# A change to a kernel

A Trainium2 kernel in raw Bass. Each change is traced through the code before it is run; then its result is given, and at the end why.

## The inputs

From the reference program:

~~~python
D_MODEL = 1024
BATCH = 1
SEQ = 512
DEPTH = 2
GRID_W = 64
CTX_LEN = 256
ROPE_THETA = 10000.0
Q_BLOCK = 128
EPS = 1e-6
CHUNK = 128
A_GROUPS = 4
A_GROUP_DIM = D_MODEL // 8
D_A = A_GROUPS * A_GROUP_DIM
B_HEADS = 8
B_KV_HEADS = 2
B_HEAD_DIM = 128
EV_A_END = 2 * D_A
EV_Q_END = EV_A_END + B_HEADS * B_HEAD_DIM
EV_K_END = EV_Q_END + B_KV_HEADS * B_HEAD_DIM
EV_IN = EV_K_END + B_KV_HEADS * B_HEAD_DIM
EV_OUT = D_A + B_HEADS * B_HEAD_DIM
D_C = D_MODEL // 2
CONV_W = 31
MLA_HEADS = 8
MLA_NOPE = 128
MLA_ROPE = 64
MLA_V = 128
Q_LORA = D_MODEL // 2
KV_LORA = D_MODEL // 4
OD_C_END = 2 * D_C
OD_Q_END = OD_C_END + Q_LORA
OD_IN = OD_Q_END + KV_LORA + MLA_ROPE
OD_OUT = D_C + MLA_HEADS * MLA_V
D_FF = 2816
FFN_CONV_W = 3
kernel_name = "hybrid_gmlp_gqa_conformer_mla_convffn_dit"
_drawn_inputs = setup_inputs
def setup_inputs(seed: int = 0) -> dict:
    key = jax.random.key(seed)
    ks = iter(jax.random.split(key, 40))
    ne, no = (DEPTH + 1) // 2, DEPTH // 2
    def nrm(shape, scale):
        return jax.random.normal(next(ks), shape, jnp.float32) * scale
    def gain(shape):
        return 1.0 + nrm(shape, 0.05)
    return dict(
        x=nrm((BATCH, SEQ, D_MODEL), 1.0),
        c=nrm((BATCH, D_MODEL), 1.0),
        ctx=nrm((BATCH, CTX_LEN, D_MODEL), 1.0),
        c_ctx=nrm((D_MODEL,), 1.0),
        mod_w=nrm((DEPTH, D_MODEL, 6 * D_MODEL), 0.5 * D_MODEL ** -0.5),
        mod_b=nrm((DEPTH, 6 * D_MODEL), 0.02),
        norm_g=gain((DEPTH, 4, D_MODEL)),
        ffn_w_in=nrm((DEPTH, D_MODEL, 2 * D_FF), D_MODEL ** -0.5),
        ffn_conv_w=nrm((DEPTH, FFN_CONV_W, D_FF), FFN_CONV_W ** -0.5),
        ffn_conv_b=nrm((DEPTH, D_FF), 0.02),
        ffn_w_out=nrm((DEPTH, D_FF, D_MODEL), D_FF ** -0.5),
        ev_w_in=nrm((ne, D_MODEL, EV_IN), D_MODEL ** -0.5),
        ev_a_ln=jnp.stack([gain((ne, D_A)), nrm((ne, D_A), 0.02)], axis=1),
        ev_w_s=nrm((ne, A_GROUPS, CHUNK, CHUNK), CHUNK ** -0.5),
        ev_b_s=1.0 + nrm((ne, A_GROUPS, CHUNK), 0.1),
        ev_qk_g=gain((ne, 2, B_HEAD_DIM)),
        ev_w_out=nrm((ne, EV_OUT, D_MODEL), EV_OUT ** -0.5),
        od_w_in=nrm((no, D_MODEL, OD_IN), D_MODEL ** -0.5),
        od_conv_w=nrm((no, CONV_W, D_C), CONV_W ** -0.5),
        od_conv_b=nrm((no, D_C), 0.02),
        od_c_ln=jnp.stack([gain((no, D_C)), nrm((no, D_C), 0.02)], axis=1),
        od_g_cq=gain((no, Q_LORA)),
        od_g_ckv=gain((no, KV_LORA)),
        od_w_uq=nrm((no, Q_LORA, MLA_HEADS * (MLA_NOPE + MLA_ROPE)), Q_LORA ** -0.5),
        od_w_ukv=nrm((no, KV_LORA, MLA_HEADS * (MLA_NOPE + MLA_V)), KV_LORA ** -0.5),
        od_w_out=nrm((no, OD_OUT, D_MODEL), OD_OUT ** -0.5),
    )
def setup_inputs(seed=0):
    import zlib
    import numpy as np
    out = dict(_drawn_inputs(seed))
    spreads = {}
    factors = {'ffn_conv_b': 7.616,
     'ev_b_s': 2.799,
     'ev_qk_g': 8.0,
     'od_conv_b': 56.976,
     'od_g_cq': 8.0,
     'od_g_ckv': 6.766,
     'od_conv_w': 3.437,
     'od_c_ln': 4.201}
    for name, (base, spread) in spreads.items():
        noise = np.random.default_rng([zlib.crc32(name.encode()), seed]).standard_normal(out[name].shape)
        drawn = base * np.exp(spread * noise) if base else spread * noise
        out[name] = jnp.asarray(drawn.astype(out[name].dtype))
    for name, factor in factors.items():
        out[name] = (out[name] * factor).astype(out[name].dtype)
    return out
~~~

## The kernel

This version passes the check below. Parts that the changes do not touch are left out, as marked.

~~~python
from contextlib import ExitStack
import numpy as np
import concourse.bass as bass
from concourse import mybir
P = 128
F32 = mybir.dt.float32
F32R = mybir.dt.float32r
ALU = mybir.AluOpType
ACT = mybir.ActivationFunctionType
AX_X = mybir.AxisListType.X
D = 1024
KD = D // P
LAT, CTX = 512, 256
TOK = LAT + CTX
LT, NT = LAT // P, TOK // P
# ... lines 16 to 18 left out
SLOT = 2048
# ... lines 20 to 22 left out
EV0 = 0
EVO0 = EV0 + N_EVZ
# ... lines 25 to 27 left out
UQ0 = OD0 + N_ODZ
UKV0 = UQ0 + N_UQ
ODO0 = UKV0 + N_UKV
F11 = ODO0 + N_OUT
F21 = F11 + N_FF1
NSLOT = F21 + N_FF2
# ... lines 34 to 40 stand in the diff
FF_UNITS = {2 + 3 * c + i: (24 + 8 * c + 3 * i, 24 + 8 * c + min(3 * i + 3, 8)) for c in range(3) for i in range(3)}
FF_UNITS.update({11 + i: (48 + 4 * i, 52 + 4 * i) for i in range(8)})
def build(nc, x, ctx, cvec, wpack, modw, modu, modb, normg, ffcw, rope_ev, rope_od, qkg, aln, wsT, bs,
          odcw, odcln, gcq, gckv, out):
    es = ExitStack()
    with es:
# ... lines 47 to 49 left out
        def sem(name):
            return es.enter_context(nc.semaphore(name))
        R_X, R_HT, R_A = 0, 24 * KIB, 72 * KIB
        R_RAW, R_WH, R_WL, R_MOD, R_GM, R_C = (138 * KIB, 154 * KIB, 170 * KIB, 186 * KIB, 194 * KIB, 202 * KIB)
        X = at("X", R_X, [P, NT, D])
        HT = at("HT", R_HT, [P, TOK // 256, 2, KD, 256], F32R)
        w_raw = [at(f"w_raw{i}", R_RAW + i * 8 * KIB, [P, SLOT]) for i in range(2)]
        w_hi = [at(f"w_hi{i}", R_WH + i * 8 * KIB, [P, SLOT], F32R) for i in range(2)]
        w_lo = [at(f"w_lo{i}", R_WL + i * 8 * KIB, [P, SLOT], F32R) for i in range(2)]
        m_raw = [at(f"m_raw{i}", off, [P, D]) for i, off in
                 enumerate((R_MOD, R_MOD + 4 * KIB, R_A + 8 * KIB, R_A + 54 * KIB, R_HT, R_HT + 4 * KIB, R_HT + 8 * KIB))]
        m_row = at("m_row", R_GM + 6 * KIB, [P, 512])
        c_rows = [[at(f"c_rows{i}{j}", off, [P, D]) for j, off in enumerate(pair)] for i, pair in
                  enumerate(((R_A, R_A + 4 * KIB), (R_HT + 12 * KIB, R_A + 60 * KIB), (R_A + 58 * KIB, R_A + 62 * KIB)))]
# ... lines 64 to 73 left out
        ident = const("ident", [P, P])
        ones = const("ones", [P, P])
        modc = const("modc", [P, 2, MODT, 2])
        modb_sb = const("modb_sb", [P, 2, MODT])
        ng = const("ng", [P, 2, 4, KD])
        cw = const("cw", [P, 2, JF, 4])
        sT = const("sT", [P, KD, 2])
        s32 = const("s32", [P, KD, 32])
        sel = const("sel", [P, 2])
        prescale = const("prescale", [P, KD, 2])
# ... lines 84 to 101 left out
        mod_raw = [at(f"mod_raw{i}", R_A + (33 + 8 * i) * KIB, [P, 4, 512]) for i in range(4)]
# ... lines 103 to 173 left out
        gate_rows = {st: nc.dram_tensor(f"gate_rows_{st}", (2, D), F32).ap() for st in ("evo", "ffo0", "odo", "ffo1")}
        PS = es.enter_context(nc.psum_tensor("PS", [P, 8, 512], F32))
        MODBANK, SELBANK = 6, 7
        def ps2(b, n):
            return PS[:, b:b + 2, :].rearrange("p a b -> p (a b)")[:, 0:n]
        landed = [sem(f"landed{i}") for i in range(2)]
# ... lines 180 to 186 stand in the diff
            return 1 if tiles == LT else 2
        NORMS = {"pre1": NT, "pre2": NT, "pre3": LT}
        OUTS = {"evo": (12, NT), "ffo0": (JF, NT), "odo": (12, LT), "ffo1": (JF, LT)}
        def adds(stage, what):
            if stage in NORMS:
                n = KD * NORMS[stage] // 2
# ... lines 193 to 199 left out
        def S(stage, what):
            name = {id(NORMS): "pre", id(OUTS): "out"}.get(id(family(stage)), stage)
            if (name, what) not in sems:
                sems[(name, what)] = sem(f"{name}_{what}")
            return sems[(name, what)]
        def since(stage, what):
            stages = family(stage)
            return sum(adds(other, what) for other in list(stages)[:list(stages).index(stage)])
# ... lines 208 to 211 left out
        def round_hi(act, n, i=None, step=2):
            r, more = n % 2, (0 if i is None else i)
            act.wait_ge(landed[r], (more * (step // 2) + (n // 2 + 1)) * 16)
            if n >= 2:
                act.wait_ge(w_used, more * step + (n - 1))
            nc.scalar.activation(w_hi[r][:, :], w_raw[r][:, :], ACT.Copy).then_inc(wh_ready, 1)
        def take_lo(dve, n, i=None, step=2):
            r, more = n % 2, (0 if i is None else i)
            dve.wait_ge(wh_ready, more * step + (n + 1))
            nc.vector.tensor_tensor(w_lo[r][:, :], w_raw[r][:, :], w_hi[r][:, :].bitcast(F32),
                                    ALU.subtract).then_inc(wl_ready, 1)
        def weights(pe, n, i=None, step=2):
            pe.wait_ge(wl_ready, (0 if i is None else i) * step + (n + 1))
        def split_mm(outs, wh, wl, xs, start, stop, slot_done=False, parts_done=None):
            last = None
            for i, (o, (xh, _)) in enumerate(zip(outs, xs)):
# ... lines 228 to 230 left out
            for i, (o, (_, xl)) in enumerate(zip(outs, xs)):
# ... lines 232 to 237 left out
        def feature_slot(ns, n, tok, between=lambda step: None, pair=2, bank=None, slot_done=False):
            b, r = 3 * (ns % 2) if bank is None else bank, n % 2
            last = None
            for mt in range(pair):
                for k in range(KD):
# ... lines 243 to 249 left out
                    last = split_mm(outs, w_hi[r][:, cols], w_lo[r][:, cols], xs, k == 0, k == KD - 1,
                                    slot_done and mt == 0 and k == 0)
            return last
        def wide(n, t, k, bank=None, w=512, slot_done=False):
            r, o, wc = n % 2, PS[:, t if bank is None else bank, 0:w], slice(k % 4 * w, k % 4 * w + w)
            xh, xl = (HT[:, t // 2, w, k, t % 2 * P:t % 2 * P + P] for w in range(2))
            mm = nc.tensor.matmul(o, xh, w_hi[r][:, wc], start=k == 0, stop=False)
            if slot_done:
                mm.then_inc(w_used, 1)
            nc.tensor.matmul(o, xh, w_lo[r][:, wc], start=False, stop=False)
            return nc.tensor.matmul(o, xl, w_hi[r][:, wc], start=False, stop=k == KD - 1)
        def w_load(sp, n, i=None):
            r, more = n % 2, (0 if i is None else i)
            if n >= 2:
                sp.wait_ge(wl_ready, more * 2 + (n - 1))
            src = wpack[n] if i is None else wpack[bass.ds(i * 2 + n, 1)].rearrange("a p c -> (a p) c")
            sp.dma_start(w_raw[r][:, :], src).then_inc(landed[r], 16)
# ... lines 267 to 274 left out
            return 0 if c < EV_CHUNKS else (1 if c == EV_CHUNKS else 2)
        def c_load(sp, phase):
            if phase == 0:
                sp.wait_ge(c_moved, 32)
            for g in range(2):
                sp.dma_start(c_rows[phase][g][:, :], c_scratch[g:g + 1].to_broadcast([P, D])).then_inc(c_moved, 16)
# ... lines 281 to 313 stand in the diff
            layer, m = CHUNKS[c]
            sets, raw = 2 if layer == 0 or m < 2 else 1, m_raw[m_buffer(u)][:, :]
            if u in (0, EV_CHUNKS * KD, (EV_CHUNKS + 1) * KD):
                dve.wait_ge(c_moved, 32 + 32 * (c_phase(c) + 1))
            dve.wait_ge(m_landed[u % 3], 16 * (u // 3 + 1))
            for g in range(sets):
                nc.vector.scalar_tensor_tensor(out=raw if g == sets - 1 else ps2(m_banks(c)[0], D), in0=raw, scalar=1.0,
                                               in1=c_rows[c_phase(c)][g][:, :], op0=ALU.mult, op1=ALU.mult,
                                               accum_out=modc[:, layer, m * KD + b, g:g + 1])
            dve.drain().then_inc(m_done, 1)
            if b == KD - 1:
                cols = modc[:, layer, m * KD:(m + 1) * KD, 0:sets]
                nc.vector.tensor_tensor(cols, cols, modb_sb[:, layer, m * KD:(m + 1) * KD].unsqueeze(2)
                                        .to_broadcast([P, KD, sets]), ALU.add).then_inc(m_evac, 1)
# ... lines 328 to 339 left out
        def prenorm_gain(dve, layer, which):
            o = 3 * which
            nc.vector.scalar_tensor_tensor(
                out=prescale[:, :, :], in0=modc[:, layer, (o + 1) * KD:(o + 2) * KD, :], scalar=1.0,
                in1=ng[:, layer, 2 * which, :].unsqueeze(2).to_broadcast([P, KD, 2]), op0=ALU.add, op1=ALU.mult)
        def pre_mean(dve, st, t):
            dve.wait_ge(S(st, "ssq"), since(st, "ssq") + t + 1)
            nc.vector.tensor_scalar(rstd[:, 8 + t:9 + t], ssq[:, 16 + t:17 + t], 1.0 / D, EPS, ALU.mult, ALU.add)\
# ... lines 348 to 352 left out
        def pre_affine(dve, st, layer, which, i0, i1):
            for i in range(i0, i1):
                g, k = divmod(i, KD)
                if st != "pre3" or not 4 <= i < KD:
# ... lines 357 to 361 left out
                    nc.vector.tensor_scalar(pre_tmps[st][i % 6][:, :], PS[:, pre_bank(st, i), 0:256],
                                            prescale[:, k, g // 2:g // 2 + 1],
# ... lines 364 to 385 left out
        def pre_affine_high(act, st, layer, which, i0, i1):
            for i in range(i0, i1):
# ... lines 388 to 395 left out
                nc.scalar.activation(HT[:, 0, 0, i, :], pre_tmps[st][i % 6][:, :], ACT.Copy).then_inc(S(st, "hi"), 1)
# ... lines 397 to 449 left out
        def out_pe(pe, st, n0, kt, tiles, before=None, norm=None, chunk=None):
# ... lines 451 to 515 left out
        def part_lo(dve, st, q, kt, tiles, A):
            dve.wait_ge(S(st, "a_hi"), since(st, "a_hi") + q + 1)
            low = a_low(st, q)[:, 0:tiles * P] if q < kt else A_low[st][:, a_tile(st, q, kt), :]
            nc.vector.tensor_tensor(low, A[:, a_tile(st, q, kt), :], a_high(st, q, kt)[:, 0:tiles * P].bitcast(F32),
                                    ALU.subtract).then_inc(S(st, "a_lo"), 1)
# ... lines 521 to 528 left out
        def out_act(act, st, n0, kt, tiles, A, before=None, early=False, beside=lambda q: None):
# ... lines 530 to 563 left out
        def out_then_norm_act(act, square, st, sp, tiles, n_next, mid=lambda: None):
# ... lines 565 to 604 left out
        def out_dve(dve, st, n0, kt, tiles, A, layer, which, before=None, chunk=None, early=False, beside=lambda q: None):
# ... lines 606 to 609 left out
            def mean(t):
                nc.vector.tensor_scalar(rstd[:, t:t + 1], ssq[:, 2 * t + 1:2 * t + 2], ssq[:, 2 * t:2 * t + 1],
                                        1.0 / D, ALU.add, ALU.mult).then_inc(S(st, "mean"), 1)
# ... lines 613 to 643 left out
            def update(t):
# ... lines 645 to 647 left out
                nc.vector.scalar_tensor_tensor(out=xt, in0=O_both[st][t][:, :, 0:512], scalar=rstd[:, t:t + 1], in1=xt,
                                               op0=ALU.mult, op1=ALU.add).then_inc(S(st, "x"), 1)
# ... lines 650 to 675 left out
        def out_then_norm_dve(dve, gated, update, sp, layer, which, tiles, n_next, mid=lambda: None):
# ... lines 677 to 821 left out
        def q_transpose(pe, u):
            h, t, w, nk, k0 = units(False)[u]
# ... lines 824 to 828 left out
        def q_copy(act, st, odd, U, u):
            h, t, w, nk, k0 = U[u]
# ... lines 831 to 837 left out
            nc.scalar.activation(dst[u % 2][:, 0:w * P], src, ACT.Copy).then_inc(S(st, "qT"), 1)
        def q_low(dve, u):
            dve.wait_ge(S("eva", "qT"), u + 1)
            n = units(False)[u][2] * P
            nc.vector.tensor_tensor(qTl[u % 2][:, 0:n], PS[:, 6, 0:n], qTh[u % 2][:, 0:n].bitcast(F32),
                                    ALU.subtract).then_inc(S("eva", "qTl"), 1)
        def attn_pe(pe, st, odd, U, lead=lambda: None, extra=lambda u: None):
            PT, Pb = (PTo, Pod) if odd else (PTe, Pe)
            def scores(u):
                h, t, w, nk, k0 = U[u]
# ... lines 848 to 913 left out
        def attn_act(act, st, odd, U, scale, extra=lambda u: None, values=lambda tiles: None):
# ... lines 915 to 931 left out
            for u, (h, t, w, nk, k0) in enumerate(U):
# ... lines 933 to 937 left out
                nc.scalar.activation(PT[u % 2][:, 0:w * nk * P], ps2(4, w * nk * P), ACT.Copy).then_inc(S(st, "pT"), 1)
# ... lines 939 to 979 left out
        def attn_pool(pool, st, U, extra):
            def q_low(u):
                h, t, w, nk, k0 = U[u]
                pool.wait_ge(S(st, "qT"), u + 1)
                nc.gpsimd.tensor_tensor(qNl[u % 2][:, :], QTn[:, h, t * P:(t + 1) * P], qNh[u % 2][:, :].bitcast(F32),
                                        ALU.subtract).then_inc(S(st, "qTl"), 1)
# ... lines 986 to 991 left out
        def rotate(dve, x0, x1, cs, sn, tA, tB):
# ... lines 993 to 997 left out
            nc.vector.tensor_tensor(x0, x0, tA, ALU.subtract)
            nc.vector.tensor_tensor(x1, x1, tB, ALU.add)
            dve.drain()
        block = es.enter_context(nc.Block())
        CLN = 22
# ... lines 1003 to 1008 left out
        def piece_of(h, part):
            return list(PIECES.values()).index((h, part))
# ... lines 1011 to 1016 left out
        @block.sync
        def _(sp):
            load_const(sp, "c", sT[:, :, :], cvec)
            for half, group in enumerate(("x", "x2")):
                load_const(sp, group, X[:, 2 * half:2 * half + 2, :],
# ... lines 1022 to 1038 stand in the diff
                sp.dma_start(c_scratch[g].rearrange("(k p) -> p k", p=P), sT[:, :, g], allow_slow_non_contiguous=True)\
                    .then_inc(c_moved, 16)
            m_load(sp, 0)
            m_load(sp, 1)
            sp.wait_ge(S("st0", "tr"), 12)
            m_load(sp, 2)
            c_load(sp, 0)
            for k in range(1, N_EVZ):
                w_load(sp, EV0 + 2 + k)
# ... lines 1048 to 1050 left out
            w_load(sp, EVO0 + 2)
# ... lines 1052 to 1055 left out
            w_load(sp, EVO0 + 3)
            for u in range(3, 5):
                m_load(sp, EV_CHUNKS * KD + u)
            w_load(sp, EVO0 + 4)
            for u in range(5, 7):
                m_load(sp, EV_CHUNKS * KD + u)
            w_load(sp, EVO0 + 5)
            m_load(sp, EV_CHUNKS * KD + 7)
            for n in range(F10, F10 + 2):
                w_load(sp, n)
# ... lines 1066 to 1071 left out
            for k in range(JF - 2):
                w_load(sp, F10 + 2 + k)
# ... lines 1074 to 1078 left out
            with sp.Fori(0, (ODO0 + 1 - n) // 2) as i:
                for u in range(2):
                    w_load(sp, n + u, i)
            sp.wait_ge(S("od", "o"), len(units(True)))
            n = ODO0 + 1
            with sp.Fori(0, (NSLOT - n) // 2) as i:
                for u in range(2):
                    w_load(sp, n + u, i)
            if (NSLOT - n) % 2:
                w_load(sp, NSLOT - 1)
# ... lines 1089 to 1093 left out
        def _(pool):
            nc.gpsimd.memset(ident[:, :], 0.0)
            nc.gpsimd.memset(ones[:, :], 1.0)
            nc.gpsimd.memset(halfneg[:, :], -0.5)
            nc.gpsimd.memset(modc[:, 1, 2 * KD:MODT, :], 0.0)
            pool.drain()
            nc.gpsimd.affine_select(out=ident[:, :], in_=ident[:, :], compare_op=ALU.not_equal, fill=1.0,
                                    base=0, pattern=[[-1, P]], channel_multiplier=1).then_inc(S("init", "ident"), 1)
            for t in range(NT):
# ... lines 1103 to 1108 stand in the diff
                    power(pool, "evz", rstd[:, MEANS[(qk + 1) // 2]], count=(qk + 1) // 2 + 1)
                pool.wait_ge(S("evz", "xn"), qk + 1)
                if qk == ROPES - 1:
                    power(pool, "vln", lnmv[:, :, 1])
                pairs = [qk_head(qk, hh)[:, 0:LT, :].rearrange("p t (i two) -> p t i two", two=2) for hh in range(2)]
                cs, sn = csn[:, 0, :, :], csn[:, 1, :, :]
# ... lines 1115 to 1122 left out
                for hh in range(2):
                    x0, x1 = pairs[hh][:, :, :, 0], pairs[hh][:, :, :, 1]
                    nc.gpsimd.tensor_tensor(x0, x0, tA[:, hh], ALU.subtract)
                    nc.gpsimd.tensor_tensor(x1, x1, tB[:, hh], ALU.add)
# ... lines 1127 to 1138 left out
            for t in range(LT):
                pool.wait_ge(S("odu", "rope"), t + 1)
                nc.gpsimd.tensor_copy(QRD[:, t, :, :].rearrange("p h (d c) -> p h d c", d=2),
                                      QR[:, t, :].rearrange("p (h c) -> p h c", c=64).unsqueeze(2)
                                      .to_broadcast([P, HEADS, 2, 64])).then_inc(S("odu", "dup"), 1)
            pool.wait_ge(S("odk", "krhi"), 1)
            for i, (a, e) in enumerate(((0, 512), (512, TOK))):
                nc.gpsimd.tensor_tensor(KRl[0:64, a:e], KRT[0:64, a:e], KRh[i][0:64, :].bitcast(F32), ALU.subtract)
            nc.gpsimd.memset(KRl[64:P, :].bitcast(F32), 0.0)
            pool.drain().then_inc(S("odk", "kr"), 1)
            def channel_sums(u):
                if u == CLN - 3:
                    pool.wait_ge(S("cln", "conv"), 1)
                    nc.gpsimd.tensor_tensor(mu[:, :], cat_od[:, 8, :], cat_od[:, 9, :], ALU.add)
                if u in (CLN - 2, CLN - 1):
                    pool.drain()
                    add = nc.gpsimd.tensor_tensor(mu[:, :], mu[:, :], cat_od[:, u + 12 - CLN, :], ALU.add)
                    if u == CLN - 1:
                        add.then_inc(S("cln", "added"), 1)
                if u in (CLN + 4, CLN + 5, CLN + 6):
# ... lines 1159 to 1161 left out
                    add = nc.gpsimd.tensor_tensor(sqs[0][:, :], sqs[0][:, :], sqs[j][:, :], ALU.add)
                    if j == 3:
                        add.then_inc(S("cln", "added"), 1)
# ... lines 1165 to 1169 left out
        def _(act):
            load_const(act, "mod", modb_sb[:, :, :], modb)
            load_const(act, "mod", ng[:, :, :, :], normg)
# ... lines 1173 to 1181 left out
            nc.scalar.activation(s32[:, :, 0:2], sT[:, :, :], ACT.Copy).then_inc(S("init", "silu"), 1)
            def x_square(t):
                nc.scalar.activation(junk[:, :], X[:, t, :], ACT.Square, accum_out=ssq[:, t:t + 1])\
                    .then_inc(S("st0", "ssq"), 1)
                act.drain()
            def turned(e):
                act.wait_ge(S("st0", "tr"), e + 1)
                nc.scalar.activation(xT[:, e // 4, 1, e % 4 * 2:e % 4 * 2 + 2, :],
                                     PS[:, e % 6, :].rearrange("p (k c) -> p k c", k=2), ACT.Copy)\
                    .then_inc(S("st0", "xT_act"), 1)
            for t in range(NT):
# ... lines 1193 to 1206 stand in the diff
                if k == 3:
                    round_hi(act, EV0 + 1)
            load_const(act, "ev", csn[:, :, :, :], rope_ev)
            load_const(act, "ev", qkgb[:, :, :], qkg)
            load_const(act, "ev", bsb[:, :], bs)
            load_const(act, "ev", ws_sb[:, :], wsT)
            for s in range(1, N_EVZ):
                round_hi(act, EV0 + s + 1)
                b = 3 * (s % 2)
                p = s // 2
                if s % 2 and p < 3:
                    for t in range(NT):
# ... lines 1219 to 1224 left out
                        if p == 0:
                            nc.scalar.activation(Kt[:, t, :], PS[:, t, 0:256], ACT.Copy)
                            last = nc.scalar.activation(V32[:, t, :], PS[:, t, 256:512], ACT.Copy)
                        else:
                            last = nc.scalar.activation(Zq[:, t, (p - 1) * 512:p * 512], PS[:, t, :], ACT.Copy)
# ... lines 1230 to 1237 left out
                if s == 9:
                    for g in range(2):
                        act.wait_ge(S("gate", "ktr"), g + 1)
                        nc.scalar.activation(KTh[:, g, :], ps2(6 if g == 0 else 0, TOK), ACT.Copy)\
# ... lines 1242 to 1244 left out
                if s in (8, 9):
                    act.wait_ge(w_used, EV0 + s + 1)
# ... lines 1247 to 1268 left out
            def cq_hi(k):
                act.wait_ge(S("odn", "tr"), k + 1)
                dst, g = (cqh[:, k, :], gq[:, k:k + 1]) if k < 4 else (ckh[:, k - 4, :], gkv[:, k - 4:k - 3])
                nc.scalar.activation(dst, latent_bank(k), ACT.Copy, scale=g).then_inc(S("odn", "hi"), 1)
            for s in range(N_ODZ):
# ... lines 1274 to 1282 left out
                if s == 4:
                    for t in range(LT):
# ... lines 1285 to 1287 left out
                        nc.scalar.activation(zq[:, t, :], PS[:, ZQ_BANKS[t], :], ACT.Copy).then_inc(S("odz", "copy"), 1)
# ... lines 1289 to 1301 left out
            def rope_out(t):
                act.wait_ge(S("odu", "rmm"), t + 1)
                nc.scalar.activation(QR[:, t, :], PS[:, t, :], ACT.Copy).then_inc(S("odu", "qr"), 1)
# ... lines 1305 to 1310 left out
            def query_out(h):
                act.wait_ge(S("odu", "qmm"), h + 1)
                nc.scalar.activation(QTn[:, h, :], PS[:, h % 4, :], ACT.Copy).then_inc(S("odu", "q"), 1)
# ... lines 1314 to 1319 left out
            for p in range(HEADS):
# ... lines 1321 to 1326 left out
                nc.scalar.activation(QS[h // 4][:, h % 4, :], PS[:, 4 + p % 4, :], ACT.Copy).then_inc(S("odu", "qshi"), 1)
            def keys_hi(q):
                act.wait_ge(S("odk", "kmm"), q + 1)
                nc.scalar.activation(KNh[:, q % 4, :], ps2(2 * (q % 2), TOK), ACT.Copy).then_inc(S("odk", "khi"), 1)
            for q in range(4):
                keys_hi(q)
                if q == 1:
                    act.wait_ge(wl_ready, UKV0 + 2)
                    nc.scalar.activation(KRh[0][:, :], KRT[:, 0:512], ACT.Copy)
                    nc.scalar.activation(KRh[1][:, :], KRT[:, 512:TOK], ACT.Copy).then_inc(S("odk", "krhi"), 1)
            def values_out(tiles):
                for t in tiles:
                    act.wait_ge(S("odk", "vmm"), t + 1)
                    nc.scalar.activation(Vod[:, t, 0:512], PS[:, 4 + t % 4, :], ACT.Copy).then_inc(S("odk", "v"), 1)
            def beside_units(u):
                if u == 0:
                    round_hi(act, ODO0)
                if u - 1 in PIECES:
                    h, part = PIECES[u - 1]
                    act.wait_ge(S("odk", "pmm"), piece_of(h, part) + 1)
                    if h is None:
                        nc.scalar.activation(Vod[:, part, 512:1024], PS[:, 6, :], ACT.Copy).then_inc(S("odk", "piece"), 1)
                    else:
                        a, e = part * 512, 512 + part * 256
                        nc.scalar.activation(KNh[:, h - 4, a:e], PS[:, 6, 0:e - a], ACT.Copy).then_inc(S("odk", "khi"), 1)
# ... lines 1352 to 1375 left out
        def _(pe):
            pe.wait_ge(S("init", "silu"), 1)
            pe.wait_ge(S("init", "zero_sel"), 2)
            def x_transposes(e):
                g = e // 4
                if e % 4 == 0:
                    pe.wait_ge(S("st0", "xn"), 2 * g + 2)
                if e >= 6:
                    mine = X_BY_ACT if e - 6 in X_BY_ACT else X_BY_DVE
                    pe.wait_ge(S("st0", "xT_act" if mine == X_BY_ACT else "xT_dve"), mine.index(e - 6) + 1)
                for k in range(2):
                    for t in range(2):
                        last = nc.tensor.transpose(PS[:, e % 6, k * 256 + t * P:k * 256 + t * P + P],
# ... lines 1389 to 1422 stand in the diff
                wide(EV0 + 1, t, 6)
                last = wide(EV0 + 1, t, 7)
                last.then_inc(S("evz", "acc"), 1)
            def key_turn(g):
                if g == 0:
                    pe.wait_ge(m_evac, EV_CHUNKS)
                else:
                    pe.wait_ge(S("evz", "u"), 1)
                for t in range(NT):
                    last = nc.tensor.transpose(ps2(6 if g == 0 else 0, TOK)[:, t * P:(t + 1) * P], Kt[:, t, g * P:(g + 1) * P],
                                               ident[:, :])
# ... lines 1434 to 1444 left out
            for s in range(2, N_EVZ):
                n, p = EV0 + s, s // 2
# ... lines 1447 to 1648 left out
        def _(dve):
            nc.vector.memset(s32[:, :, :], 0.0).then_inc(S("init", "zero_sel"), 1)
            dve.wait_ge(S("init", "ident"), 1)
            nc.vector.reduce_max(sel[:, :], ident[:, :].rearrange("p (g c) -> p c g", c=32)[:, 0:2, :], AX_X)\
                .then_inc(S("init", "zero_sel"), 1)
            const_ready(dve, "mod", 2)
            def x_mean(t):
                dve.wait_ge(S("st0", "ssq"), t + 1)
                nc.vector.tensor_scalar(rstd[:, t:t + 1], ssq[:, t:t + 1], 1.0 / D, EPS, ALU.mult, ALU.add)\
                    .then_inc(S("st0", "mean"), 1)
            def x_norm(t):
                dve.wait_ge(S("st0", "rstd"), t + 1)
                nc.vector.tensor_scalar(xn0[:, t, :], X[:, t, :], rstd[:, t:t + 1], None, ALU.mult)\
                    .then_inc(S("st0", "xn"), 1)
            def turned(e):
                dve.wait_ge(S("st0", "tr"), e + 1)
                nc.vector.tensor_copy(xT[:, e // 4, 1, e % 4 * 2:e % 4 * 2 + 2, :],
                                      PS[:, e % 6, :].rearrange("p (k c) -> p k c", k=2))\
                    .then_inc(S("st0", "xT_dve"), 1)
            def x_affine(k):
                tmp = tmp0[k % 3][:, :].rearrange("p (g c) -> p g c", g=3)
                if k == 0:
                    dve.drain()
                    dve.wait_ge(S("st0", "xT_act"), X_BY_ACT.index(8) + 1)
                if k == 4:
                    dve.wait_ge(S("st0", "xT_act"), X_BY_ACT.index(10) + 1)
                if k >= 3:
                    dve.wait_ge(S("st0", "hi"), k - 2)
                for g0, g1, which in ((0, 2, 0), (2, 3, 1)):
                    last = nc.vector.tensor_scalar(tmp[:, g0:g1, :], xT[:, g0:g1, 1, k, :],
                                                   prescale[:, k, which:which + 1], modc[:, 0, k, which:which + 1],
                                                   ALU.mult, ALU.add)
                last.then_inc(S("st0", "aff"), 1)
            def x_low(k):
                dve.wait_ge(S("st0", "hi"), k + 1)
                nc.vector.tensor_tensor(HT[:, :, 1, k, :], tmp0[k % 3][:, :].rearrange("p (g c) -> p g c", g=3),
                                        HT[:, :, 0, k, :].bitcast(F32), ALU.subtract).then_inc(S("st0", "lo"), 1)
# ... lines 1686 to 1726 stand in the diff
                dve.wait_ge(S("evz", "rstd"), p + 1)
                for qk in ((0,), (1, 2), (3, 4))[p]:
                    c0, step = head_cols(qk)
                    for t in range(NT):
                        for hh in range(2):
                            z, c = qk_head(qk, hh)[:, t, :], c0 + step * t + hh
# ... lines 1733 to 1736 left out
            for s in range(1, N_EVZ):
                if s == 9:
                    for g in (1, 0):
                        dve.wait_ge(S("gate", "kT"), g + 1)
                        nc.vector.tensor_tensor(KTl[:, g, :], ps2(6 if g == 0 else 0, TOK), KTh[:, g, :].bitcast(F32),
                                                ALU.subtract).then_inc(S("gate", "kTl"), 1)
                if s < 9:
                    take_lo(dve, EV0 + s + 1)
                if s in (2, 4, 6):
                    p = s // 2 - 1
                    dve.wait_ge(S("evz", "ssq"), p + 1)
                    nc.vector.tensor_scalar(rstd[:, MEANS[p]], ssq[:, MEANS[p]], 1.0 / P, EPS, ALU.mult, ALU.add)\
# ... lines 1749 to 1753 left out
                if s == 8:
# ... lines 1755 to 1761 left out
                    nc.vector.tensor_scalar(lnmv[:, :, 1], lnmv[:, :, 1], 1.0, EPS, ALU.mult, ALU.add)\
# ... lines 1763 to 1765 left out
                    for step in range(3):
                        for t in range(NT):
                            if step == 0:
                                nc.vector.tensor_scalar(Zv[:, t, :], Zv[:, t, :], lnmv[:, t, 0:1], lnmv[:, t, 1:2],
                                                        ALU.subtract, ALU.mult)
                            else:
                                last = nc.vector.tensor_tensor(Zv[:, t, :], Zv[:, t, :], alnb[:, step - 1, :],
                                                               ALU.mult if step == 1 else ALU.add)
# ... lines 1774 to 1811 left out
            def low(k):
# ... lines 1813 to 1815 left out
                nc.vector.scalar_tensor_tensor(out=lo, in0=latent_bank(k), scalar=g, in1=hi.bitcast(F32), op0=ALU.mult,
                                               op1=ALU.subtract).then_inc(S("odn", "lo"), 1)
# ... lines 1818 to 1875 left out
            def rope_lo(p):
# ... lines 1877 to 1879 left out
                nc.vector.tensor_tensor(qs, PS[64:P, 4 + p % 4, :], qs.bitcast(F32), ALU.subtract)                    .then_inc(S("odu", "qs"), 1)
# ... lines 1881 to 1897 left out
            def beside_units(u):
                if u == 1:
                    take_lo(dve, ODO0)
                if u - 1 in PIECES and PIECES[u - 1][0] is not None:
# ... lines 1902 to 1904 left out
                    nc.vector.tensor_tensor(KNl[:, h - 4, a:e], PS[:, 6, 0:e - a], KNh[:, h - 4, a:e].bitcast(F32),
                                            ALU.subtract).then_inc(S("odk", "piece"), 1)
# ... lines 1907 to 1952 left out
def _slots_in(w, groups):
    out = []
    for cols in groups:
        s = np.zeros((P, KD, 256), w.dtype)
        s[:, :, :len(cols)] = w[:, cols].reshape(KD, P, len(cols)).transpose(1, 0, 2)
        out.append(s.reshape(P, SLOT))
    return out
def _slots_out(w):
# ... lines 1961 to 1963 left out
    for h in range(2):
        t = np.zeros((per * 4, P, 512), w.dtype)
        t[per * 4 - kt:] = w[:, h * 512:h * 512 + 512].reshape(kt, P, 512)
        out += [t[4 * i:4 * i + 4].transpose(1, 0, 2).reshape(P, SLOT) for i in range(per)]
    return out
def _k_cols(w, cols):
    kt = w.shape[0] // P
    out = np.zeros((P, SLOT), w.dtype)
    out[:, :kt * len(cols)] = w[:, cols].reshape(kt, P, len(cols)).transpose(1, 0, 2).reshape(P, kt * len(cols))
    return out
def _rope(d_rot):
    n = d_rot // 4
    freq = np.float32(10000.0) ** (-np.arange(n, dtype=np.float32) / np.float32(n))
    row = np.repeat(np.arange(LAT // 64, dtype=np.float32), 64)
    col = np.tile(np.arange(64, dtype=np.float32), LAT // 64)
    ang = np.concatenate([row[:, None] * freq, col[:, None] * freq], -1).astype(np.float32)
    cs = np.stack([np.cos(ang), np.sin(ang)]).astype(np.float32)
    return np.ascontiguousarray(cs.reshape(2, LT, P, d_rot // 2).transpose(2, 0, 1, 3))
def kernel(x, c, ctx, c_ctx, mod_w, mod_b, norm_g, ffn_w_in, ffn_conv_w, ffn_conv_b, ffn_w_out,
# ... lines 1983 to 1986 left out
    def cols(a):
        a = np.asarray(a)
        return np.ascontiguousarray(np.moveaxis(a.reshape(*a.shape[:-1], -1, P), -1, 0))
    def spread(a):
        return np.ascontiguousarray(np.broadcast_to(np.asarray(a)[None], (P, *a.shape)))
# ... lines 1992 to 1997 stand in the diff
    slots += _slots_in(ev, [r(0, 256), r(256, 512)])
    slots += _slots_out(np.concatenate([np.asarray(ev_w_out[0])[512:], np.asarray(ev_w_out[0])[:512]]))
    def ffn(layer):
        w = np.asarray(ffn_w_in[layer])
        return _slots_in(w, [np.concatenate([r(P * j, P * j + P), r(FF + P * j, FF + P * j + P)]) for j in range(JF)]) \
            + _slots_out(np.asarray(ffn_w_out[layer]))
    slots += ffn(0)
    conv = _slots_in(od, [np.concatenate([r(P * j, P * j + P), r(512 + P * j, 512 + P * j + P)]) for j in range(4)])
# ... lines 2006 to 2008 left out
    uq, ukv = np.asarray(od_w_uq[0]), np.asarray(od_w_ukv[0])
    slots += [_k_cols(uq, np.concatenate([r(192 * h + P, 192 * h + 192) for h in range(HEADS)]))]
    slots += [_k_cols(uq, np.concatenate([r(192 * h, 192 * h + P) for h in range(4 * s, 4 * s + 4)])) for s in range(2)]
    slots += [_k_cols(ukv, np.concatenate([r(256 * h, 256 * h + P) for h in range(4 * s, 4 * s + 4)]
                                          + [r(256 * h + P, 256 * h + 256) for h in range(4 * s, 4 * s + 4)]))
              for s in range(2)]
    slots += _slots_out(np.concatenate([np.asarray(od_w_out[0])[512:], np.asarray(od_w_out[0])[:512]]))
    slots += ffn(1)
    cvec = np.stack([np.asarray(c)[0], np.asarray(c_ctx)]).reshape(2, KD, P).transpose(2, 1, 0)
    ffc = np.concatenate([np.asarray(ffn_conv_w), np.asarray(ffn_conv_b)[:, None]], 1)
    occ = np.concatenate([np.asarray(od_conv_w)[0], np.asarray(od_conv_b)], 0)
    arrays = dict(
        x=np.asarray(x)[0], ctx=np.asarray(ctx)[0], cvec=cvec, wpack=np.stack(slots), modw=mw, modu=mu,
        modb=cols(mod_b), normg=cols(norm_g),
        ffcw=cols(ffc).transpose(0, 1, 3, 2), rope_ev=_rope(128), rope_od=_rope(64),
        qkg=spread(np.asarray(ev_qk_g)[0]), aln=spread(np.asarray(ev_a_ln)[0]),
        wsT=np.asarray(ev_w_s)[0].transpose(2, 0, 1).reshape(P, 512),
        bs=spread(np.asarray(ev_b_s)[0].reshape(512)),
        odcw=cols(occ).transpose(0, 2, 1), odcln=cols(np.asarray(od_c_ln)[0]).transpose(0, 2, 1),
        gcq=cols(np.asarray(od_g_cq)[0]), gckv=cols(np.asarray(od_g_ckv)[0]),
    )
    arrays = {k: np.ascontiguousarray(v) for k, v in arrays.items()}
# ... lines 2031 to 2035 left out
    return got.results[0]["out"].reshape(1, LAT, D)
~~~

## The check

Each version is built for the chip and then run in the instruction-level simulator with its race detector on. The run must end, and the outputs must be finite and agree with the reference within bounds. A version can fail by a data race, a semaphore race, a deadlock, NaN or inf, wrong values, a read of memory that it has not written, or a refusal by the build. The simulator fills memory that was never written with NaN and refuses most reads of bytes that still belong to an earlier tile.

## Change 1, to the kernel above

~~~diff
--- before.py
+++ after.py
@@ -34,7 +34,8 @@
 MODT = 6 * KD
 CHUNKS = [(0, 2), (0, 3), (0, 4), (0, 5)] + [(1, m) for m in range(6)]
 EV_CHUNKS = 2
-X_BY_ACT, X_BY_DVE = (0, 1, 2, 4, 6, 8, 10), (3, 5, 7, 9, 11)
+X_BY_ACT, X_BY_DVE = (0, 2, 4, 6, 8, 7, 10), (1, 3, 5, 9, 11)
+FIRST_MODS = ((0, 1), (1, 1), (2, 2), (4, 2), (6, 2))
 PAIRS = 4
 EV_UNITS = {1: (0, 3), 2: (3, 6), 3: (6, 8), 4: (8, 10), 5: (10, 13), 6: (13, 16)}
 OUT_UNITS = {3 + 2 * i: 16 + i for i in range(8)}
@@ -180,7 +181,7 @@
         wh_ready, wl_ready, w_used = sem("wh_ready"), sem("wl_ready"), sem("w_used")
         m_landed = [sem(f"m_landed{i}") for i in range(3)]
         m_done, m_evac, c_moved = sem("m_done"), sem("m_evac"), sem("c_moved")
-        mod_landed = [sem(f"mod_landed{i}") for i in range(4)]
+        mod_landed = [sem(f"mod_landed{i}") for i in range(len(FIRST_MODS))]
         stored = sem("stored")
         sems = {}
         def gate_sets(tiles):
@@ -281,33 +282,37 @@
         def m_banks(c):
             return (4, 5) if c == EV_CHUNKS else (MODBANK, SELBANK)
         def mod_products(pe, c):
-            pe.wait_ge(mod_landed[c], 32)
+            k0, nk = FIRST_MODS[c]
+            pe.wait_ge(mod_landed[c], 16 * nk)
             for i in range(2):
                 for g in range(4):
-                    last = nc.tensor.matmul(PS[32 * g:32 * g + 32, MODBANK, :], s32[:, 4 * i + g, :],
-                                            mod_raw[(2 * c + i) % 4][:, g, :], start=i == 0, stop=i == 1,
-                                            tile_position=(0, 32 * g))
+                    raw = mod_raw[k0 % 4 + i][:, g, :] if nk == 2 else \
+                        mod_raw[k0][:, 2 * i + g // 2, g % 2 * 256:g % 2 * 256 + 256]
+                    last = nc.tensor.matmul(PS[32 * g:32 * g + 32, MODBANK, 0:256 * nk], s32[:, 4 * i + g, :], raw,
+                                            start=i == 0, stop=i == 1, tile_position=(0, 32 * g))
             last.then_inc(S("st0", "mod"), 1)
         def mod_turn(pe, c):
             pe.wait_ge(S("st0", "row"), c + 1)
-            for j in range(4):
+            for j in range(2 * FIRST_MODS[c][1]):
                 last = nc.tensor.matmul(PS[:, SELBANK, 384 + 2 * j:386 + 2 * j], m_row[:, j * P:(j + 1) * P], sel[:, :],
                                         start=True, stop=True)
             last.then_inc(S("st0", "turn"), 1)
         def mod_rows(dve, c):
+            w = 256 * FIRST_MODS[c][1]
             dve.wait_ge(S("st0", "mod"), c + 1)
-            nc.vector.tensor_copy(m_row[:, :], PS[:, MODBANK, :]).then_inc(S("st0", "row"), 1)
+            nc.vector.tensor_copy(m_row[:, 0:w], PS[:, MODBANK, 0:w]).then_inc(S("st0", "row"), 1)
         def mod_columns(dve, c):
+            k0, nk = FIRST_MODS[c]
             dve.wait_ge(S("st0", "turn"), c + 1)
             nc.vector.tensor_tensor(
-                modc[:, 0, 0:16, :].rearrange("p (m k) s -> p m k s", m=2)[:, :, 2 * c:2 * c + 2, :],
-                PS[:, SELBANK, 384:392].rearrange("p (m k s) -> p m k s", m=2, k=2),
-                modb_sb[:, 0, 0:16].rearrange("p (m k) -> p m k", m=2)[:, :, 2 * c:2 * c + 2].unsqueeze(3)
-                .to_broadcast([P, 2, 2, 2]), ALU.add)
+                modc[:, 0, 0:16, :].rearrange("p (m k) s -> p m k s", m=2)[:, :, k0:k0 + nk, :],
+                PS[:, SELBANK, 384:384 + 4 * nk].rearrange("p (m k s) -> p m k s", m=2, k=nk),
+                modb_sb[:, 0, 0:16].rearrange("p (m k) -> p m k", m=2)[:, :, k0:k0 + nk].unsqueeze(3)
+                .to_broadcast([P, 2, nk, 2]), ALU.add)
             dve.drain()
             nc.vector.scalar_tensor_tensor(
-                out=prescale[:, 2 * c:2 * c + 2, :], in0=modc[:, 0, KD + 2 * c:KD + 2 * c + 2, :], scalar=1.0,
-                in1=ng[:, 0, 0, 2 * c:2 * c + 2].unsqueeze(2).to_broadcast([P, 2, 2]), op0=ALU.add, op1=ALU.mult)
+                out=prescale[:, k0:k0 + nk, :], in0=modc[:, 0, KD + k0:KD + k0 + nk, :], scalar=1.0,
+                in1=ng[:, 0, 0, k0:k0 + nk].unsqueeze(2).to_broadcast([P, nk, 2]), op0=ALU.add, op1=ALU.mult)
             dve.drain()
         def m_unit(dve, u):
             c, b = divmod(u, KD)
@@ -1022,17 +1027,19 @@
                            x.rearrange("(t p) d -> p t d", p=P)[:, 2 * half:2 * half + 2, :])
             load_const(sp, "xc", X[:, LT:NT, :], ctx.rearrange("(t p) d -> p t d", p=P))
             def mod_load(i):
+                c = i if i < 2 else i // 2 + 1
                 if i >= 4:
-                    sp.wait_ge(S("st0", "mod"), i // 2 - 1)
-                sp.dma_start(mod_raw[i % 4][:, :, :].rearrange("p k c -> p (k c)"), modw[i]).then_inc(mod_landed[i // 2], 16)
+                    sp.wait_ge(S("st0", "mod"), (1, 2, 3, 3)[i - 4])
+                sp.dma_start(mod_raw[i % 4][:, :, :].rearrange("p k c -> p (k c)"), modw[i]).then_inc(mod_landed[c], 16)
             mod_load(0)
+            sp.dma_start(w_raw[0][:, 0:512], wpack[EV0][:, 0:512]).then_inc(S("st0", "wraw"), 16)
             mod_load(1)
-            w_load(sp, EV0)
-            for i in range(2, 6):
+            sp.dma_start(w_raw[0][:, 512:], wpack[EV0][:, 512:]).then_inc(landed[0], 16)
+            mod_load(2)
+            mod_load(3)
+            w_load(sp, EV0 + 1)
+            for i in range(4, 8):
                 mod_load(i)
-            w_load(sp, EV0 + 1)
-            mod_load(6)
-            mod_load(7)
             w_load(sp, EV0 + 2)
             sp.wait_ge(S("init", "silu"), 1)
             for g in range(2):
@@ -1103,6 +1110,9 @@
                 pool.wait_ge(S("st0", "mean"), t + 1)
                 nc.gpsimd.tensor_tensor(rstd[:, t:t + 1], rstd[:, t:t + 1], halfneg[:, 0:1], ALU.pow)\
                     .then_inc(S("st0", "rstd"), 1)
+            for i, (a, e) in enumerate(((0, 512), (512, 1024))):
+                pool.wait_ge(S("st0", "whi"), i + 1)
+                nc.gpsimd.tensor_tensor(w_lo[0][:, a:e], w_raw[0][:, a:e], w_hi[0][:, a:e].bitcast(F32), ALU.subtract)                    .then_inc(S("st0", "wlo"), 1)
             const_ready(pool, "ev", 4)
             for qk in range(ROPES):
                 if qk in (0, 1, 3):
@@ -1193,14 +1203,18 @@
                 if t % 2 == 0:
                     const_ready(act, ("x", "x2", "xc")[t // 2], 1)
                 x_square(t)
-            for e in X_BY_ACT[:-1]:
+            for e in X_BY_ACT[:5]:
                 turned(e)
-            act.wait_ge(landed[0], 16)
+            act.wait_ge(S("st0", "wraw"), 16)
             nc.scalar.activation(w_hi[0][:, 0:512], w_raw[0][:, 0:512], ACT.Copy).then_inc(S("st0", "whi"), 1)
-            turned(X_BY_ACT[-1])
+            turned(X_BY_ACT[5])
             for k in range(KD):
+                if k == 1:
+                    turned(X_BY_ACT[6])
+                    act.wait_ge(landed[0], 16)
+                    nc.scalar.activation(w_hi[0][:, 512:1024], w_raw[0][:, 512:1024], ACT.Copy).then_inc(S("st0", "whi"), 1)
                 if k == 2:
-                    nc.scalar.activation(w_hi[0][:, 512:], w_raw[0][:, 512:], ACT.Copy).then_inc(wh_ready, 1)
+                    nc.scalar.activation(w_hi[0][:, 1024:], w_raw[0][:, 1024:], ACT.Copy).then_inc(wh_ready, 1)
                 act.wait_ge(S("st0", "aff"), k + 1)
                 nc.scalar.activation(HT[:, :, 0, k, :], tmp0[k % 3][:, :].rearrange("p (g c) -> p g c", g=3), ACT.Copy)\
                     .then_inc(S("st0", "hi"), 1)
@@ -1389,34 +1403,36 @@
                                                    xn0[:, 2 * g + t, (e % 4 * 2 + k) * P:(e % 4 * 2 + k + 1) * P],
                                                    ident[:, :])
                 last.then_inc(S("st0", "tr"), 1)
+            for e in range(60):
+                nc.tensor.transpose(PS[:, SELBANK, 0:P], ident[:, :], ident[:, :])
             for e in range(8):
                 x_transposes(e)
             mod_products(pe, 0)
             x_transposes(8)
-            x_transposes(9)
             mod_turn(pe, 0)
-            x_transposes(10)
-            x_transposes(11)
+            for e in range(9, 12):
+                x_transposes(e)
             mod_products(pe, 1)
             def low_ready(k):
                 pe.wait_ge(S("st0", "lo"), k + 1)
             for k in range(6):
-                if k in (1, 4):
+                if k < 2:
+                    pe.wait_ge(S("st0", "wlo"), k + 1)
+                if k in (2, 4):
                     weights(pe, EV0 + k // 4)
-                if k == 0:
-                    pe.wait_ge(S("st0", "wlo"), 1)
-                    pe.wait_ge(S("st0", "xT_act"), len(X_BY_ACT))
                 low_ready(k)
                 for t in range(NT):
-                    if k == 0 and t == NT - 1:
-                        pe.wait_ge(S("st0", "xT_dve"), len(X_BY_DVE))
+                    if k == 0:
+                        by_act = 6 + t in X_BY_ACT
+                        pe.wait_ge(S("st0", "xT_act" if by_act else "xT_dve"),
+                                   (X_BY_ACT if by_act else X_BY_DVE).index(6 + t) + 1)
                     last = wide(EV0 + k // 4, t, k)
+                    if t == 0 and k in (0, 1, 3, 5):
+                        mod_turn(pe, (k + 3) // 2)
                 if k == 3:
                     last.then_inc(w_used, 1)
                 if k in (0, 2, 4):
-                    mod_turn(pe, k // 2 + 1)
-                if k in (1, 3):
-                    mod_products(pe, (k + 3) // 2)
+                    mod_products(pe, k // 2 + 2)
             low_ready(6)
             low_ready(7)
             for t in range(NT):
@@ -1686,41 +1702,39 @@
             x_mean(0)
             x_mean(1)
             x_norm(0)
+            x_norm(1)
             x_mean(2)
-            x_norm(1)
             x_mean(3)
             x_norm(2)
             x_norm(3)
+            turned(1)
             x_mean(4)
+            turned(3)
             x_mean(5)
             x_norm(4)
             x_norm(5)
-            for e in (3, 5, 7):
-                turned(e)
             mod_rows(dve, 0)
+            turned(5)
+            mod_columns(dve, 0)
+            x_affine(0)
+            mod_rows(dve, 1)
+            x_low(0)
             turned(9)
-            dve.wait_ge(S("st0", "whi"), 1)
-            nc.vector.tensor_tensor(w_lo[0][:, 0:512], w_raw[0][:, 0:512], w_hi[0][:, 0:512].bitcast(F32), ALU.subtract)\
-                .then_inc(S("st0", "wlo"), 1)
-            mod_columns(dve, 0)
-            for c in range(4):
+            mod_columns(dve, 1)
+            x_affine(1)
+            turned(11)
+            x_low(1)
+            dve.wait_ge(wh_ready, EV0 + 1)
+            nc.vector.tensor_tensor(w_lo[0][:, 1024:], w_raw[0][:, 1024:], w_hi[0][:, 1024:].bitcast(F32), ALU.subtract)                .then_inc(wl_ready, 1)
+            for c in range(1, 4):
+                mod_rows(dve, c + 1)
+                mod_columns(dve, c + 1)
                 x_affine(2 * c)
                 x_affine(2 * c + 1)
                 x_low(2 * c)
-                if c == 0:
-                    turned(11)
-                    x_low(1)
-                    dve.wait_ge(wh_ready, EV0 + 1)
-                    nc.vector.tensor_tensor(w_lo[0][:, 512:], w_raw[0][:, 512:], w_hi[0][:, 512:].bitcast(F32), ALU.subtract)\
-                        .then_inc(wl_ready, 1)
-                if c < 3:
-                    mod_rows(dve, c + 1)
-                if c > 0:
-                    x_low(2 * c + 1)
+                x_low(2 * c + 1)
                 if c == 1:
                     take_lo(dve, EV0 + 1)
-                if c < 3:
-                    mod_columns(dve, c + 1)
             const_ready(dve, "ev", 4)
             dve.wait_ge(S("init", "silu"), 1)
             def head_norms(p):
@@ -1992,6 +2006,8 @@
     ev, od = np.asarray(ev_w_in[0]), np.asarray(od_w_in[0])
     r = np.arange
     mw = np.asarray(mod_w)[0, :, :SLOT].reshape(2, 4, P, 2, 4, 256).transpose(4, 0, 2, 1, 3, 5).reshape(8, P, SLOT)
+    single = np.asarray(mod_w)[0, :, :SLOT].reshape(KD, P, 2, KD, P)[:, :, :, :2].transpose(3, 1, 0, 2, 4).reshape(2, P, SLOT)
+    mw = np.concatenate([single, mw[2:]])
     mu = np.concatenate([np.asarray(mod_w)[layer, :, m * D:(m + 1) * D].T.reshape(KD, P, D) for layer, m in CHUNKS])
     slots = [_k_cols(ev[512 * h:512 * h + 512], cols) for cols in (r(2048, 2560), r(1024, 1536), r(1536, 2048), r(512, 1024))
              for h in range(2)]
~~~

### Trace

1. The diff in order:
- Constants: `X_BY_ACT` and `X_BY_DVE` exchange turns 1 and 7, and `FIRST_MODS` has five entries (k0, nk).
- Semaphores: `mod_landed` grows from 4 to 5.
- `mod_products`, `mod_turn`, `mod_rows`, `mod_columns`: widths follow nk. They touch banks 6 and 7, `m_row`, `modc` and `prescale`.
- SP: `mod_load` gets new waits. Slot EV0 arrives as two DMAs, columns 0:512 on `wraw` and 512:2048 on `landed[0]`.
- Pool: it computes `w_lo[0]` columns 0:512 and 512:1024, waiting on `whi` and incrementing `wlo`.
- ACT: `w_hi[0]` is rounded in three pieces, and turn 7 moves to ACT.
- PE: 60 warm-up transposes go to bank 7, and waits and mod work are re-placed.
- DVE: the opening is reordered, and its last `w_lo[0]` piece is 1024:2048.
- Host: `single` replaces the first two blocks of `mw`.

2. Host layout. `single` has axes (kb, p, kk, m, col), so kk starts at kk*256 in a row. PE reads `mod_raw[k0][:, 2*i + g//2, g%2*256:...]`. The offset is 512*(2i+g//2)+256*(g%2) = 256*(4i+g), the kk that `s32[:, 4*i+g]` needs. For i=1, g=3 it is 1792 = 256*7. The 256 outputs are (m, col), so two turns write columns 384:388, read as m=2, k=1, s=2. Pairs with k0=2,4,6 keep the old block layout in `mw[2:]`. Values match.

3. `mod_load` counts. i=0,1 go to semaphores 0,1, and i=2..7 to 2,2,3,3,4,4. Waits are 16 for nk=1 and 32 for nk=2, which match. Reuse: i=4 overwrites buffer 0 after mod>=1, i=5 overwrites buffer 1 after mod>=2, and i=6,7 overwrite buffers 2,3 after mod>=3, the product that read them. Closed.

4. Banks 6 and 7. PE runs products 0, turn 0, products 1. Then come k=0: turn 1, products 2; k=1: turn 2; k=2: products 3; k=3: turn 3; k=4: products 4; k=5: turn 4. Each turn(c) waits `row` c+1 before products(c+1) rewrites bank 6. DVE issues rows(c+1) after columns(c), which waited `turn` and drains, so neither bank 7 nor `m_row` is rewritten under a reader. Warm-up transposes read `ident`; PE waits `zero_sel` 2, whose second increment follows DVE's wait on `ident`. They write bank 7 columns 0:128 before any later turn on the same engine. The fp32 result is overwritten or ignored.

5. x turns. ACT order is 0,2,4,6,8,7,10, and DVE order is 1,3,5,9,11; both match the tuples. Before the wide matmul at k=0, t=0..5, PE waits act 4, act 6, act 5, dve 4, act 7, dve 5 for turns 6..11. `x_affine(0)` needs turns 0,4,8 and waits act 5. k=2 needs 1,5,9, all DVE, with drains in `mod_columns(1)` and `(2)` between. k=4 waits act 7, covering 2,6,10. k=6 needs 3,7,11; turn 7 is ACT's sixth, before that act 7, and turn 11 precedes drains. All inputs are covered.

6. `tmp0`. `x_affine(3)` rewrites buffer 0 after `hi`>=1 and after `x_low(0)` on DVE. `x_affine(5)` rewrites buffer 2 after `hi`>=3 and `x_low(2)`. `x_affine(7)` waits `hi`>=5. `prescale` for k=1 comes from columns(1), and for 2,3 from columns(2), before use.

7. Could the new waits form a cycle? DVE columns(1) waits turn 2, which PE reaches after wide t=0 at k=0. That needs lo 1, wlo 1, act 4 and row 2, all earlier. ACT reaches turn 10 after `aff` 1. DVE rows(2) needs mod 3, after PE's t=5, whose dve 5 came from the earlier `turned(11)`. Pool needs only `whi`. No cycle appears.

8. Weight pieces at the readers. PE at k=0 waits wlo 1 (columns 0:512), at k=1 wlo 2 (512:1024), and at k=2 `wl_ready`>=1 (1024:2048). Each PE read is covered. Pool's operands are SBUF only, which is legal for it.

9. Who protects `w_raw[0]` from its next load? `w_load(sp, EV0 + 2)` has n=2, r=0 and waits `wl_ready`>=n-1 = 1, then writes all 2048 columns. Before the change DVE did both `w_lo[0]` pieces in order, so that increment covered every subtraction. Now `wl_ready` 1 comes from DVE's piece 1024: only, while Pool still reads `w_raw[0][:, a:e]` for 0:1024. Does another chain bring `wlo` to SP?

10. Pool piece 0: SP's `mod_load(6)` and `(7)` wait mod>=3. Products 2 is issued at the end of k=0, after PE waited wlo 1, so the first read is ordered before SP's load. Pool piece 1 increments wlo to 2, which PE first waits at the start of k=1, after products 2. SP waits no mod value above 3 before this load.

11. Could DVE carry it? Before its `wl_ready` increment it waits turn 2 (k=0, t=0), `hi` 2 and `wh_ready` 1. Those come from PE before k=1 and from ACT, which never waits `wlo`. `wh_ready` 1 follows ACT's `whi` 2 and so merely permits Pool's second subtraction; it does not show that it finished. Columns(2), which waits turn 3 and would follow wlo 2, comes after the increment. The Trainium skill's architecture page says engines run in parallel and synchronise only through semaphores. Nothing therefore orders Pool's read of `w_raw[0][:, 512:1024]` before the DMA of slot 2 writes those bytes.

12. Is the next `w_hi[0]` or `w_lo[0]` write exposed too? `round_hi(EV0+2)` waits `w_used` 1, which PE sets at k=3 after wlo 2, and `take_lo` follows `wh_ready` 3. Those two are ordered; only the raw buffer is left open.

13. Layout, counts and banks hold. The fault is a missing order between a Pool read and a DMA write. Pool may usually finish first in time, yet no wait establishes it, so the race detector is expected to report it before any value goes wrong.

Verdict before the run: it fails with a data race (chance of passing: 8 in 100).

### Result

The version failed with a data race.

~~~text
RaceCondition: Single-core race (core 0)
WRITE(w_raw0_51) without proper synchronization with prior op READ(w_raw0_51) which is Pool instruction #18, but this WRITE is only synchronized with Pool instructions through #17. The current op is SDMA packets on HWDGE queue of SP (qSPDynamicHW) engines 0,1,2,3,4,5,6,7,8,9,10,11,12,13,14,15 (#15 on engine 0).
Prior Instruction I-595 :  PL TensorTensor wait:S[st0_whi]>=2 out=[dt.float32r@w_lo0_55_set+512:[[2048, 128], [1, 512]]] in=[dt.float32@w_raw0_51_set+512:[[2048, 128], [1, 512]], dt.float32@w_hi0_53_set+512:[[2048, 128], [1, 512]]] op=AluOpType.subtract  update:S[st0_wlo]++1
Current Instruction I-261 :  SP DMACopy wait:S[wl_ready]>=1 out=[dt.float32@w_raw0_51_set:[[2048, 128], [1, 2048]]] in=[dt.float32@wpack_set+524288:[[2048, 128], [1, 2048]]] queue=qSPDynamicHW mode=Copy oob_is_err=True cce_op=AluOpType.bypass single_packet=False ant_dge_precooked=True  update:S[landed0]+=16
~~~

## Trying a fix

Steps 9 to 11 found it. I-595 is Pool's second subtraction, reading `w_raw0` from column 512 and raising `st0_wlo`; I-261, the slot 2 load, waits only `wl_ready` 1. SP must wait for `wlo` 2, just before that load, sparing the shared `w_load`.

~~~diff
--- before.py
+++ after.py
@@ -1041,4 +1041,5 @@
             for i in range(4, 8):
                 mod_load(i)
+            sp.wait_ge(S("st0", "wlo"), 2)
             w_load(sp, EV0 + 2)
             sp.wait_ge(S("init", "silu"), 1)
~~~

Count 2 arrives only when both Pool subtractions have completed, and `wl_ready` 1 still covers DVE's piece, so all readers of `w_raw[0]` precede the load. Pool needs only `whi` 2, which ACT reaches from `aff` 1 and data already loaded, never from slot 2, so no cycle appears. The remaining risk is a second fault hidden behind this race, perhaps in overlaid buffers on lines left out; it seems small. Chance of passing: 87 in 100.

The patched version passed the check.

The pass confirms that waiting for both Pool subtractions removes the race, though the patched version was not run on a chip. The patch cures the fault. It gives up the overlap of slot 2's load, and of SP's later DMAs, with Pool's second subtraction; the first was already ordered before them. DVE could wait before raising `wl_ready` instead. The forecast's "Pool needs only `whi` 2" omits its earlier `mean` waits; ACT also waits `tr` 11. Neither needs slot 2.

## Why change 1 failed

A load may rewrite a buffer only after waits or explicit drains that cover every engine's last read of it. Before the change DVE subtracted both pieces of slot 0 in order and put the `wl_ready` increment on the second, so one count covered both.

The rule comes from the code and the message. A chip has the same missing order. If Pool were late, columns 512:1024 of slot 0's low part could be formed from slot 2's data. The ACT and DVE work in between makes that likely rare; it is not run.

The trace in hindsight. The forecast of a data race was right. Step 9 decided it, by asking which engines' reads `wl_ready` 1 still covers. Steps 10 and 11 hold: they followed the indirect chains value by value and found none that carries Pool's second piece to SP. Step 7's "Pool needs only `whi`" leaves out the same `mean` waits as the forecast of the fix; its finding of no cycle stands. The pass of the patched version supports steps 2 to 8 and 12 on layout, counts, banks, cycles and reuse, since the lines those steps test stay as they were.

To carry over. When part of the reading of a buffer moves to another engine with its own semaphore, check that the wait guarding the buffer's next load covers that engine's last read, directly or through a chain followed value by value.
